# A change to a kernel

A Trainium2 kernel in Tile. Each change is traced through the code before it is run; then its result is given, and at the end why.

## The inputs

From the reference program:

~~~python
D_MODEL = 1024
BATCH = 1
SEQ = 512
DEPTH = 1
N_HEADS = 8
HEAD_DIM = 64
V_DIM = 2 * HEAD_DIM
QK_WIDTH = N_HEADS * 2 * HEAD_DIM
ATTN_WIDTH = N_HEADS * V_DIM
LRU_WIDTH = D_MODEL
LRU_BLOCKS = 8
LRU_BLOCK = LRU_WIDTH // LRU_BLOCKS
CONV_WIDTH = 4
LRU_C = 8.0
D_FF = 4 * D_MODEL
N_BUCKETS = 32
MAX_DISTANCE = 128
Q_BLOCK = 128
EPS = 1e-6
IN_WIDTH = 3 * QK_WIDTH // 2 * 0 + QK_WIDTH + QK_WIDTH + ATTN_WIDTH + 2 * LRU_WIDTH + 2 * D_MODEL
kernel_name = 'hybrid_diffattn_rglru_gated_block'
_drawn_inputs = setup_inputs
def setup_inputs(seed: int = 0) -> dict:
    key = jax.random.key(seed)
    ks = jax.random.split(key, 24)
    f32 = jnp.float32
    nrm = lambda k, shape, scale: jax.random.normal(k, shape, f32) * scale
    gain = lambda k, shape: 1.0 + 0.05 * jax.random.normal(k, shape, f32)
    x = jax.random.normal(ks[0], (BATCH, SEQ, D_MODEL), f32)
    u = jax.random.uniform(ks[15], (DEPTH, LRU_WIDTH), f32, minval=0.9, maxval=0.999)
    a0 = u ** (1.0 / LRU_C)
    lru_lambda = jnp.log(a0) - jnp.log1p(-a0)
    return {
        'x': x,
        'norm_mix_g': gain(ks[1], (DEPTH, D_MODEL)),
        'w_in': nrm(ks[2], (DEPTH, D_MODEL, IN_WIDTH), D_MODEL ** -0.5),
        'q_norm_g': gain(ks[3], (DEPTH, HEAD_DIM)),
        'k_norm_g': gain(ks[4], (DEPTH, HEAD_DIM)),
        'lambda_q1': nrm(ks[5], (DEPTH, HEAD_DIM), 0.1),
        'lambda_k1': nrm(ks[6], (DEPTH, HEAD_DIM), 0.1),
        'lambda_q2': nrm(ks[7], (DEPTH, HEAD_DIM), 0.1),
        'lambda_k2': nrm(ks[8], (DEPTH, HEAD_DIM), 0.1),
        'subln_g': gain(ks[9], (DEPTH, V_DIM)),
        'conv_w': nrm(ks[10], (DEPTH, CONV_WIDTH, LRU_WIDTH), CONV_WIDTH ** -0.5),
        'conv_b': nrm(ks[11], (DEPTH, LRU_WIDTH), 0.02),
        'w_rg_a': nrm(ks[12], (DEPTH, LRU_BLOCKS, LRU_BLOCK, LRU_BLOCK), LRU_BLOCK ** -0.5),
        'b_rg_a': nrm(ks[13], (DEPTH, LRU_BLOCKS, LRU_BLOCK), 0.02),
        'w_rg_x': nrm(ks[14], (DEPTH, LRU_BLOCKS, LRU_BLOCK, LRU_BLOCK), LRU_BLOCK ** -0.5),
        'b_rg_x': nrm(ks[16], (DEPTH, LRU_BLOCKS, LRU_BLOCK), 0.02),
        'lru_lambda': lru_lambda,
        'w_proj_attn': nrm(ks[17], (DEPTH, ATTN_WIDTH, D_MODEL), ATTN_WIDTH ** -0.5),
        'w_proj_rnn': nrm(ks[18], (DEPTH, LRU_WIDTH, D_MODEL), LRU_WIDTH ** -0.5),
        'w_out': nrm(ks[19], (DEPTH, D_MODEL, D_MODEL), D_MODEL ** -0.5),
        'norm_mlp_g': gain(ks[20], (DEPTH, D_MODEL)),
        'w_up': nrm(ks[21], (DEPTH, D_MODEL, D_FF), D_MODEL ** -0.5),
        'w_down': nrm(ks[22], (DEPTH, D_FF, D_MODEL), D_FF ** -0.5),
        'rel_bias': nrm(ks[23], (N_BUCKETS, N_HEADS), 0.5),
    }
def setup_inputs(seed=0):
    import zlib
    import numpy as np
    out = dict(_drawn_inputs(seed))
    spreads = {}
    factors = {'k_norm_g': 2.701, 'lambda_q1': 64.0, 'lambda_k2': 3.396, 'b_rg_a': 64.0, 'b_rg_x': 39.255}
    for name, (base, spread) in spreads.items():
        noise = np.random.default_rng([zlib.crc32(name.encode()), seed]).standard_normal(out[name].shape)
        drawn = base * np.exp(spread * noise) if base else spread * noise
        out[name] = __import__('jax').numpy.asarray(drawn.astype(out[name].dtype))
    for name, factor in factors.items():
        out[name] = (out[name] * factor).astype(out[name].dtype)
    return out
~~~

## The kernel

This version passes the check below. Parts that the changes do not touch are left out, as marked.

~~~python
import math
from contextlib import ExitStack
import numpy as np
import concourse.bass as bass
import concourse.tile as tile
from concourse import mybir
from concourse.masks import make_identity
from concourse._compat import with_exitstack
F32 = mybir.dt.float32
F32R = mybir.dt.float32r
I32 = mybir.dt.int32
AF = mybir.ActivationFunctionType
# ... lines 13 to 15 left out
P = 128
S = 512
DM = 1024
NT = S // P
KT = DM // P
# ... lines 21 to 27 left out
C_CW, C_CB, C_BA, C_BX, C_LM, C_QG, C_KG, C_SG, C_G1, C_G2 = 0, 32, 40, 48, 56, 64, 65, 66, 67, 75
NSM = 83
@with_exitstack
def tile_block(ctx: ExitStack, tc: tile.TileContext, x, w_in, w_rga, w_rgx, w_pa, w_pr, w_o,
               w_up, w_dn, rel_bias, smalls, lamv, onehot, out):
    nc = tc.nc
    cp = ctx.enter_context(tc.tile_pool(name="cp", bufs=1))
    dp = ctx.enter_context(tc.tile_pool(name="dp", bufs=1, space=bass.MemoryType.DRAM))
    wp = ctx.enter_context(tc.tile_pool(name="wp", bufs=3))
    hp = ctx.enter_context(tc.tile_pool(name="hp", bufs=1))
    sm = ctx.enter_context(tc.tile_pool(name="sm", bufs=4))
    es_ps = ExitStack()
    def psum_pool(name):
        es_ps.close()
        return es_ps.enter_context(tc.tile_pool(name=name, bufs=1, space=bass.MemoryType.PSUM, reuse_waits="tile"))
# ... lines 43 to 51 left out
                ins = f(*a, **k)
                i = ins.ins if hasattr(ins, "ins") else ins
                if self.engine in last:
                    tc.add_manual_dep(i, last[self.engine], ORDER, reason="order")
                last[self.engine] = i.name
                return ins
            return go
    V, A, G, T = InOrder(nc.vector), InOrder(nc.scalar), InOrder(nc.gpsimd), nc.tensor
    def psum(tag):
        return pp.tile([P, 512], F32, tag=tag, name=tag, bufs=nb[tag])
    slots = [4]
# ... lines 63 to 69 stand in the diff
            return self
# ... lines 71 to 81 stand in the diff
            assert pool or slots[0] > 0
            slots[0] -= 0 if pool else 1
            self.fetch()
            n = len(self.units)
            raw, a = self.raw[n], self.reqs[n][1]
            hi, lo = ((pool or wp).tile([P, a, 1024 // a], F32R, tag=t, name=t, bufs=2 if pool else 4) for t in ("whi", "wlo"))
            A.copy(hi, raw)
            V.tensor_tensor(out=lo, in0=raw, in1=hi.bitcast(F32), op=ALU.subtract)
            self.raw[n] = None
            self.units.append((hi, lo))
            self.fetch()
        def pump(self):
            if slots[0] > 0 and len(self.units) < min(len(self.reqs), self.pos + self.ahead):
                self.cast()
        def get(self):
            if len(self.units) == self.pos:
                self.cast()
            self.pos += 1
            return self.units[self.pos - 1]
        def free(self):
            slots[0] += 1
    def mm3(o, l, r, first, last):
        T.matmul(o, l[0], r[0], start=first, stop=False)
        T.matmul(o, l[0], r[1], start=False, stop=False)
        T.matmul(o, l[1], r[0], start=False, stop=last)
    def split(hi, lo, src, scale=None):
        if scale is None:
            A.copy(hi, src)
            V.tensor_tensor(out=lo, in0=src, in1=hi.bitcast(F32), op=ALU.subtract)
        else:
            A.activation(hi, src, AF.Copy, scale=scale)
            V.scalar_tensor_tensor(out=lo, in0=src, scalar=scale, in1=hi.bitcast(F32), op0=ALU.mult, op1=ALU.subtract)
    def cols_proj(ws, acts, done, by_col=False, nu=2):
        kn = 4 * nu
        going.append(1)
        if by_col:
            us, ps = [ws.get() for _ in range(nu)], []
            for c in range(2):
                cs = slice(c * P, (c + 1) * P)
                ps.append(psum("acc"))
                for k in range(kn):
                    hi, lo = us[k // 4]
                    mm3(ps[c], (hi[:, k % 4, cs], lo[:, k % 4, cs]), acts(k), k == 0, k == kn - 1)
                    if k % 4 == 3:
                        if c == 1:
                            ws.free()
                        else:
                            ws.pump()
                        if c + k == kn:
                            done(ps)
# ... lines 132 to 135 left out
        for u in range(nu):
            hi, lo = ws.get()
            for k in range(4):
                kk = 4 * u + k
                r = acts(kk)
                for c in range(2):
                    cs = slice(c * P, (c + 1) * P)
                    mm3(ps[c], (hi[:, k, cs], lo[:, k, cs]), r, kk == 0, kk == kn - 1)
                if k == 3:
                    ws.free()
                if kk == kn - 1:
                    done(ps)
                    going.pop()
                ws.pump()
                yield 1.3
    def run(g):
        for _ in g:
            pass
    owed, going = [0.0], []
    def fill_in(filler, amount):
        owed[0] += amount
        while owed[0] > 0:
            got = next(filler, None)
            if got is None:
                owed[0] = 0.0
                break
# ... lines 162 to 168 left out
    G.memset(ones, 1.0)
    warm = cp.tile([P, 1], F32, name="warm")
    A.activation(warm, ones, AF.Tanh)
    mhalf = cp.tile([P, 16], F32, name="mhalf")
    G.memset(mhalf, -0.5)
    def rstd_of(dst, ss, n, width):
        t = sm.tile([P, width], F32, tag="ms", name="ms")
        V.tensor_scalar(out=t, in0=ss, scalar1=1.0 / n, scalar2=EPS, op0=ALU.mult, op1=ALU.add)
        G.tensor_tensor(out=dst, in0=t, in1=mhalf[:, :width], op=ALU.pow)
    hT = hp.tile([P, 2, KT, S], F32R, tag="hT", name="hT")
    hT = [hT[:, j] for j in range(2)]
    smt = cp.tile([P, NSM], F32, name="smt")
# ... lines 181 to 185 left out
    def tok_proj(bank, ws, t):
# ... lines 187 to 192 left out
        wa.pump()
# ... lines 194 to 198 left out
            wa.cols(w_in, o + 256 * j)
    wa.cols(w_in, OGA + 768)
    for j in range(4):
        wa.cols(w_in, OGR + 256 * j)
    for j in range(4):
        wa.cols(w_pa, 256 * j)
    wb = Weights(1, 1)
    for j in range(4):
        wb.cols(w_in, OX + 256 * j).cols(w_in, OG + 256 * j)
    for j in range(4):
        wb.cols(w_pr, 256 * j)
# ... lines 210 to 217 stand in the diff
    def weight_sums():
# ... lines 219 to 236 stand in the diff
        ws_owed[0] += amount
        while ws_owed[0] >= 1.0:
            ws_owed[0] -= 1.0
            next(ws_gen, None)
    R, aT, mT = [None] * KT, [None] * NH, [None] * KT
    tgr, tga = [None] * KT, [None] * KT
    es_act = ExitStack()
    actp = es_act.enter_context(tc.tile_pool(name="actp", bufs=16, side="right", reuse_waits="tile"))
    def unit(name, dt=F32R):
        return actp.tile([P, 2, S], dt, tag="unit", name=name)
    def gate_out(dst, j, ps, rb=None):
        u = unit("gate", F32)
        for c in range(2):
            src = ps[c]
            if rb is not None:
                src = u[:, c, :]
                V.tensor_tensor(out=src, in0=ps[c], in1=rb, op=ALU.mult)
            A.activation(u[:, c, :], src, AF.Tanh, scale=0.5)
            dst[2 * j + c] = u[:, c, :]
    with tc.tile_pool(name="p1", bufs=1) as p1:
        on = p1.tile([P, P], F32, name="on")
        G.memset(on, 1.0)
# ... lines 259 to 261 left out
        for n in range(16):
            T.matmul(pw[:, :256], zero[:, :P], zero, start=True, stop=True)
        ssq = p1.tile([P, S], F32, name="ssq")
        xT = p1.tile([P, KT, S], F32, name="xT")
        hu = [p1.tile([P, KT, S], F32R, name=f"hu{z}", tag=f"hu{z}") for z in range(2)]
        raws = [[(wp if u else p1).tile([P, 4, 256], F32, name="wraw", tag="wraw", bufs=2) for u in range(2)] for z in range(2)]
        pieces = ((0, 1), (1, 2), (2, 4), (4, 6), (6, 8))
        for k0, k1 in pieces:
            nc.sync.dma_start(xT[:, k0:k1, :], x[k0 * P:k1 * P, :].rearrange("(k p) s -> p k s", p=P))
            if k0 == 0:
                nc.sync.dma_start(smt, smalls)
            for z in range(2):
                c0 = 256 * (k0 % 4)
                nc.sync.dma_start(raws[z][k0 // 4][:, k0 % 4:(k1 - 1) % 4 + 1, :],
                                  w_in[k0 // 4, OGA // 256 + z][:, c0:c0 + 256 * (k1 - k0)].rearrange("p (k c) -> p k c", c=256))
        wa.fetch()
        ws = [[[wp.tile([P, 4, 256], F32R, tag=t, name=t, bufs=4) for t in ("whi", "wlo")] for u in range(2)] for z in range(2)]
        ps = [[psum("at"), psum("at")] for z in range(2)]
        for k0, k1 in pieces:
            u, kk = k0 // 4, slice(k0 % 4, (k1 - 1) % 4 + 1)
            for k in range(k0, k1):
                split(hu[0][:, k, :], hu[1][:, k, :], xT[:, k, :], smt[:, C_G1 + k:C_G1 + k + 1])
                if k == k0:
                    for z in range(2):
                        split(ws[z][u][0][:, kk, :], ws[z][u][1][:, kk, :], raws[z][u][:, kk, :])
            for k in range(k0, k1):
                sq = ssq if k == 0 else p1.tile([P, S], F32, tag="sq", name="sq", bufs=2)
                A.activation(sq, xT[:, k, :], AF.Square)
                if k:
                    V.tensor_tensor(out=ssq, in0=ssq, in1=sq, op=ALU.add)
# ... lines 292 to 299 left out
        slots[0] = 2
        wa.cast()
        pr = psum("at")
        for t in range(NT):
            T.matmul(pr[:, t:t + 1], ssq[:, t * P:(t + 1) * P], ones, start=True, stop=True)
        rs = sm.tile([P, NT], F32, tag="rs4", name="rs4")
        rstd_of(rs, pr[:, :NT], DM, NT)
        dg = p1.tile([P, S], F32, name="dg", tag="sq", bufs=2)
        for t in range(NT):
            A.activation(dg[:, t * P:(t + 1) * P], ident, AF.Copy, scale=rs[:, t:t + 1])
        two(6)
        wa.cast()
        rb = p1.tile([P, S], F32, name="rb")
        gu = cols_proj(wa, lambda k: (hu[0][:, k, :], hu[1][:, k, :]), lambda ps: gate_out(tga, 2, ps, rb))
        pb = psum("acc")
        T.matmul(pb, on, dg, start=True, stop=True)
        V.tensor_copy(rb, pb)
        two(7)
        slots[0] += 2
        for k in range(KT + 1):
            if k < KT:
                V.tensor_tensor(out=xT[:, k, :], in0=xT[:, k, :], in1=rb, op=ALU.mult)
            if k > 0:
                split(hT[0][:, k - 1, :], hT[1][:, k - 1, :], xT[:, k - 1, :], smt[:, C_G1 + k - 1:C_G1 + k])
                next(gu)
        wa.pump()
# ... lines 326 to 328 left out
    V.tensor_scalar(out=qg, in0=smt[:, C_QG:C_QG + 1], scalar1=0.125, scalar2=None, op0=ALU.mult)
    kg = smt[:, C_KG:C_KG + 1]
    sg = cp.tile([P, 1], F32, name="sg")
    V.tensor_scalar(out=sg, in0=smt[:, C_SG:C_SG + 1], scalar1=1.0 - LAMBDA_INIT, scalar2=None, op0=ALU.mult)
    hb = cp.tile([P, 16], F32, name="hb")
    V.tensor_scalar(out=hb, in0=smt[:, C_BA:C_BA + 16], scalar1=0.5, scalar2=None, op0=ALU.mult)
    lneg = cp.tile([P, 1], F32, name="lneg")
    sp = cp.tile([P, 2, KT], F32, name="sp")
    tdram = dp.tile([NH, TW], F32, name="tdram")
    trep = [dp.tile([1, P * TW], F32, name=f"trep{h}", tag=f"trep{h}") for h in range(NH)]
    rdram = dp.tile([NH, S], F32, name="rdram")
    es_at = ExitStack()
    wk = es_at.enter_context(tc.tile_pool(name="wk", bufs=1, reuse_waits="tile"))
    toep = [wk.tile([P, S], F32, tag=f"toep{h}", name=f"toep{h}") for h in range(NH)]
    PT = []
    for half in range(2):
        PT.append([wk.tile([P, 2 + 2 * half, 256], F32R, name=f"pt{half}{z}", tag=f"pt{half}{z}") for z in range(2)])
        for z in range(2):
            G.memset(PT[half][z][:, 1 + 2 * half, 0:P].bitcast(F32), 0.0)
    def work(name):
        return wk.tile([P, S], F32, tag="pe", name=name, bufs=5)
    def bias_table():
        parts = ((0, 512), (512, 128))
        ohs = []
        for c0, n in parts:
            o = work("oh")
            nc.sync.dma_start(o[:64, :n], onehot[:, c0:c0 + n])
            ohs.append(o)
        rb = sm.tile([64, 32], F32, name="rbt", tag="rbt", bufs=1)
        G.memset(rb, 0.0)
        G.memset(rb[32:33, :], MASKED)
        nc.sync.dma_start(rb[0:NBUCKET, 0:NH], rel_bias)
        yield
        for (c0, n), o in zip(parts, ohs):
            ps = psum("at")
            T.matmul(ps[:32, :n], rb, o[:64, :n], start=True, stop=True)
            tb = work("tb")
            V.tensor_copy(tb[:32, :n], ps[:32, :n])
            nc.sync.dma_start(tdram[:, c0:c0 + n], tb[:NH, :n])
        yield
        for h in range(NH):
            nc.sync.dma_start(trep[h].rearrange("o (r y) -> o r y", r=P),
                              tdram[h:h + 1, :].rearrange("h (o y) -> h o y", o=1).broadcast_to([1, P, TW]))
            yield
            t0 = trep[h][0:1, :]
            nc.sync.dma_start(toep[h], bass.AP(tensor=t0.tensor, offset=t0.offset + 127, ap=[[TW - 1, P], [1, S]]))
    def lam_diff(lt):
        lv = lt[:, :256].rearrange("p (a b c) -> p a b c", a=2, b=2)
        pv = lt[:, 256:384].rearrange("p (a c) -> p a c", a=2)
        V.tensor_tensor(out=pv, in0=lv[:, :, 0, :], in1=lv[:, :, 1, :], op=ALU.mult)
        t2 = lambda n: sm.tile([P, 2], F32, name=n, tag=n, bufs=1)
        ls, le = t2("ls"), t2("le")
        V.tensor_reduce(out=ls, in_=pv, axis=AX.X, op=ALU.add)
        A.activation(le, ls, AF.Exp)
        V.scalar_tensor_tensor(out=lneg, in0=le[:, 1:2], scalar=-LAMBDA_INIT, in1=le[:, 0:1], op0=ALU.add, op1=ALU.subtract)
    def softplus():
        lam = smt[:, C_LM:C_LM + KT]
        t8 = lambda n: sm.tile([P, KT], F32, name=n, tag=n, bufs=1)
        ab, e, den, s, s2, po, tmp, mx = (t8(n) for n in ("ab", "e", "den", "s", "s2", "po", "tmp", "mxl"))
        V.tensor_scalar(out=mx, in0=lam, scalar1=-1.0, scalar2=0.0, op0=ALU.mult, op1=ALU.max)
        V.memset(po, 1.0 / 17.0)
        A.activation(ab, lam, AF.Abs)
        A.activation(e, ab, AF.Exp, scale=-1.0)
        yield
        V.tensor_scalar(out=den, in0=e, scalar1=2.0, scalar2=None, op0=ALU.add)
# ... lines 394 to 396 left out
        V.tensor_tensor(out=s, in0=e, in1=tmp, op=ALU.mult)
        yield
        V.tensor_tensor(out=s2, in0=s, in1=s, op=ALU.mult)
# ... lines 400 to 405 left out
        V.tensor_tensor(out=tmp, in0=po, in1=s, op=ALU.mult)
        yield
        V.scalar_tensor_tensor(out=den, in0=tmp, scalar=2.0, in1=mx, op0=ALU.mult, op1=ALU.add)
        yield
        V.tensor_scalar(out=sp[:, 0, :], in0=den, scalar1=-4.0, scalar2=None, op0=ALU.mult)
        V.tensor_scalar(out=sp[:, 1, :], in0=den, scalar1=2.0, scalar2=None, op0=ALU.mult)
        yield
    def qkv_pair(j, qk, v):
# ... lines 414 to 432 left out
        def turn(qi, qn, gsc, hh):
            ps = psum("at")
            for t in range(NT):
                c0 = 256 * (t % 2) + P * hh
                T.transpose(out=ps[:, t * P:(t + 1) * P], in_=qn[t // 2][:, c0:c0 + P], identity=ident)
# ... lines 438 to 443 left out
        for o, qi, gsc in ((OQ, 0, qg), (OK_, 1, kg), (OV, None, None)):
            for t, cost in enumerate(proj(o, banks[o])):
                half.append(None)
# ... lines 447 to 449 left out
                if t % 2 == 1:
# ... lines 451 to 453 left out
                    else:
                        vt = wk.tile([P, 2, 2, 256], F32R, tag="v", name="v", bufs=4)
                        split(vt[:, 0], vt[:, 1], b.rearrange("p (t c) -> p t c", t=2))
                        v.append(vt)
                if pend and t >= 2:
                    turn(*pend.pop(0))
                    cost += 0.45
                yield cost
# ... lines 462 to 467 left out
    def attention(fills, qks, vs, pads):
# ... lines 469 to 471 left out
        def logits(s):
# ... lines 473 to 477 left out
            for a, (x0, y0) in enumerate(((0, 0), (0, 1), (1, 0))):
                for c in range(2):
                    r = slice(64 * c, 64 * c + 64)
                    T.matmul(lg[c][:, :N], qT[r, x0, i * P:(i + 1) * P], kT[r, y0, :N], start=a == 0, stop=a == 2)
            st[s] = lg
        def soft_a(s):
# ... lines 484 to 487 left out
            pe = [work("pe") for _ in range(2)]
            for c in range(2):
                V.tensor_tensor_reduce(out=pe[c][:, :n], in0=lg[c][:, :n], in1=toep[h][:, 384 - P * i:512], scale=1.0,
                                       scalar=-3e38, op0=ALU.add, op1=ALU.max, accum_out=mx[:, c:c + 1])
            nm = sm.tile([P, 2], F32, tag="nm", name="nm")
            V.tensor_scalar(out=nm, in0=mx, scalar1=-1.0, scalar2=None, op0=ALU.mult)
            sums = sm.tile([P, 2], F32, tag="sums", name="sums")
            for c in range(2):
                A.activation(pe[c][:, :n], pe[c][:, :n], AF.Exp, bias=nm[:, c:c + 1], accum_out=sums[:, c:c + 1])
            st[s] = pe, sums
        def soft_b(s):
# ... lines 499 to 501 left out
            V.reciprocal(rc, sums)
            r2 = sm.tile([P, 1], F32, tag="r2", name="r2")
            V.tensor_scalar(out=r2, in0=rc[:, 1:2], scalar1=lneg, scalar2=None, op0=ALU.mult)
            V.tensor_scalar(out=pe[0][:, :n], in0=pe[0][:, :n], scalar1=rc[:, 0:1], scalar2=None, op0=ALU.mult)
            V.scalar_tensor_tensor(out=pe[0][:, :n], in0=pe[1][:, :n], scalar=r2, in1=pe[0][:, :n], op0=ALU.mult, op1=ALU.add)
            st[s] = pe[0]
        def turn(s):
            i = s % NT
            tp = psum("at")
            for b in range(i + 1):
                T.transpose(out=tp[:, b * P:(b + 1) * P], in_=st[s][:, b * P:(b + 1) * P], identity=ident)
# ... lines 513 to 528 left out
        def post_a(h):
            o = st["av", h]
            of = wk.tile([P, S], F32, tag="of", name="of", bufs=2)
            sq = wk.tile([P, S], F32, tag="osq", name="osq")
            A.copy(of, o)
            A.activation(sq, o, AF.Square)
            st["of", h] = of, sq
        def post_b(h):
            of, sq = st["of", h]
            ps = psum("at")
            for t in range(NT):
                T.matmul(ps[:, t:t + 1], sq[:, t * P:(t + 1) * P], ones, start=True, stop=True)
            rs = sm.tile([P, NT], F32, tag="rs4", name="rs4")
            rstd_of(rs, ps[:, :NT], P, NT)
            G.dma_start(rdram[h, :].rearrange("(p t) -> p t", p=P), rs)
        def post_c(h):
            rb_ = wk.tile([P, S], F32, tag="osq", name="rb")
            G.dma_start(rb_, rdram[h:h + 1, :].broadcast_to([P, S]))
            st["rb", h] = rb_
        def post_d(h):
            of = st["of", h][0]
            ov = of.rearrange("e (t p) -> e p t", t=NT)
            V.tensor_tensor(out=ov, in0=ov, in1=st["rb", h].rearrange("e (p t) -> e p t", t=NT), op=ALU.mult)
            aT[h] = unit("aT")
            split(aT[h][:, 0, :], aT[h][:, 1, :], of, sg)
        acts = {}
        def at(step, f, *a):
            acts.setdefault(step, []).append((f, a))
# ... lines 557 to 570 left out
        for step in sorted(acts):
            j = step // (2 * NT)
            if step >= 37:
                wb.pump()
            if step == 30:
                wa.ahead = wa.raws = 1
            if step == 36:
                wb.fetch()
            if step % (2 * NT) == 0 and j < NH // 2:
                run(fills[j])
                owed[0] = 0.0
            while step == NT * NH + 6 and going:
                next(ga)
            for f, a in sorted(acts[step], key=lambda z: order.index(z[0])):
# ... lines 585 to 591 stand in the diff
        def w2(name, dt=F32, bufs=2):
            return rp.tile([P, S], dt, tag=name, name=name, bufs=bufs)
        graw = rp.tile([P, 2, 2, P], F32, tag="graw", name="graw")
        for z, wsrc in enumerate((w_rga, w_rgx)):
            nc.sync.dma_start(graw[:, z], wsrc[2 * j:2 * j + 2].rearrange("n e f -> e n f"))
        gw = [rp.tile([P, 2, 2, P], F32R, tag=f"gw{z}", name=f"gw{z}") for z in range(2)]
        c1 = math.sqrt(2.0 / math.pi)
        d = [dict() for _ in range(2)]
        both = range(2)
        cw = lambda tap, c: smt[:, C_CW + 8 * tap + 2 * j + c:C_CW + 8 * tap + 2 * j + c + 1]
        def conv(px):
            def head():
                split(gw[0], gw[1], graw)
                for c in both:
                    t = 2 * j + c
                    d[c]["xc"] = w2("xc")
                    A.activation(d[c]["xc"], px[c], AF.Identity, scale=cw(3, c), bias=smt[:, C_CB + t:C_CB + t + 1])
            def tap(n):
                sh = 3 - n
                for c in both:
                    xc = d[c]["xc"]
                    V.scalar_tensor_tensor(out=xc[:, sh:], in0=px[c][:, :S - sh], scalar=cw(n, c), in1=xc[:, sh:], op0=ALU.mult, op1=ALU.add)
            def tail():
                for c in both:
                    d[c]["x2"] = w2("xh", F32R), w2("xl", F32R)
                    split(*d[c]["x2"], d[c]["xc"])
            return [head] + [lambda n=n: tap(n) for n in range(3)] + [tail]
        def gelu(pg):
            def a():
                for c in both:
                    d[c]["q"] = w2("q")
                    A.activation(d[c]["q"], pg[c], AF.Square)
                for c in both:
                    V.tensor_scalar(out=d[c]["q"], in0=d[c]["q"], scalar1=0.044715 * c1, scalar2=c1, op0=ALU.mult, op1=ALU.add)
            def b():
                for c in both:
                    V.tensor_tensor(out=d[c]["q"], in0=pg[c], in1=d[c]["q"], op=ALU.mult)
                for c in both:
                    A.activation(d[c]["q"], d[c]["q"], AF.Tanh)
            def e():
                for c in both:
                    V.scalar_tensor_tensor(out=d[c]["q"], in0=d[c]["q"], scalar=1.0, in1=pg[c], op0=ALU.add, op1=ALU.mult)
            return [a, b, e]
        def gates():
            for c in both:
                t = 2 * j + c
                th = []
                for z in range(2):
                    ps = psum("at")
                    mm3(ps, (gw[0][:, z, c, :], gw[1][:, z, c, :]), d[c]["x2"], True, True)
                    tt = w2(f"tt{z}")
                    A.activation(tt, ps, AF.Tanh, scale=0.5, bias=hb[:, 8 * z + t:8 * z + t + 1])
                    th.append(tt)
                d[c]["th"] = th
                ae = d[c]["ae"] = w2("ae")
                A.activation(ae, th[0], AF.Exp, scale=sp[:, 0, t:t + 1], bias=sp[:, 0, t:t + 1])
                A.activation(th[0], th[0], AF.Tanh, scale=sp[:, 1, t:t + 1], bias=sp[:, 1, t:t + 1])
        def lru():
            def a():
                for c in both:
                    w, ae = d[c]["th"][0], d[c]["ae"]
                    V.scalar_tensor_tensor(out=w, in0=ae, scalar=1.0, in1=w, op0=ALU.add, op1=ALU.mult)
            def b():
                for c in both:
                    w, ae = d[c]["th"][0], d[c]["ae"]
                    V.scalar_tensor_tensor(out=ae, in0=w, scalar=2.0, in1=w, op0=ALU.subtract, op1=ALU.mult)
                for c in both:
                    A.activation(d[c]["ae"], d[c]["ae"], AF.Sqrt, scale=-0.25)
            def e():
                for c in both:
                    V.scalar_tensor_tensor(out=d[c]["th"][1], in0=d[c]["th"][1], scalar=1.0, in1=d[c]["xc"], op0=ALU.add, op1=ALU.mult)
            def f():
                for c in both:
                    w = d[c]["th"][0]
                    A.activation(w, w, AF.Identity, scale=-1.0, bias=ones)
            def g():
                for c in both:
                    V.tensor_tensor(out=d[c]["th"][1], in0=d[c]["th"][1], in1=d[c]["ae"], op=ALU.mult)
            def h():
                for c in both:
                    V.tensor_tensor_scan(out=d[c]["ae"], data0=d[c]["th"][0], data1=d[c]["th"][1], initial=0.0, op0=ALU.mult, op1=ALU.add)
            def i():
                for c in both:
                    V.scalar_tensor_tensor(out=d[c]["q"], in0=d[c]["q"], scalar=0.5, in1=d[c]["ae"], op0=ALU.mult, op1=ALU.mult)
            def k():
                for c in both:
                    t = 2 * j + c
                    R[t] = rp.tile([P, 2, S], F32R, tag="R", name="R", bufs=8)
# ... lines 680 to 682 left out
    def gate(dst, js):
        for j in js:
            yield from cols_proj(wa, h_act, lambda ps: gate_out(dst, j, ps), nb["at"] == 5)
    def y_attn():
        for j in range(4):
            def done(ps, j=j):
                for c in range(2):
                    d = tga[2 * j + c]
                    V.scalar_tensor_tensor(out=d, in0=d, scalar=1.0, in1=ps[c], op0=ALU.add, op1=ALU.mult)
            yield from cols_proj(wa, lambda k: (aT[k][:, 0, :], aT[k][:, 1, :]), done)
    def y_rnn(mh):
        for j in range(4):
            def done(ps, j=j):
                for c in range(2):
                    t = 2 * j + c
                    m = tgr[t]
                    V.scalar_tensor_tensor(out=m, in0=m, scalar=1.0, in1=ps[c], op0=ALU.add, op1=ALU.mult)
                    V.tensor_tensor(out=m, in0=m, in1=tga[t], op=ALU.add)
                    mT[t] = mh[0][:, t, :], mh[1][:, t, :]
                    split(mT[t][0], mT[t][1], m, 0.5)
            yield from cols_proj(wb, lambda k: (R[k][:, 0, :], R[k][:, 1, :]), done)
# ... lines 704 to 707 left out
    nc.sync.dma_start(lt[:, :256].rearrange("p (a b c) -> p a b c", a=2, b=2),
                      lamv.rearrange("(o a b c) -> o a b c", o=1, a=2, b=2).broadcast_to([P, 2, 2, 64]))
    spg = softplus()
    qks, vs = [{} for _ in range(4)], [[] for _ in range(4)]
    attention([qkv_pair(j, qks[j], vs[j]) for j in range(4)] + [ga], qks, vs, [3.6] * 4 + [2.8])
    while going:
        next(ga)
    wb.pump()
    es_at.close()
    pp = psum_pool("ppb")
    nb = {"acc": 6, "at": 2}
    with tc.tile_pool(name="rp", bufs=1, reuse_waits="tile") as rp:
        fill = chain(ga, y_attn())
# ... lines 721 to 727 stand in the diff
                spare[0] -= 1
                side.pop(0)()
            spare[0] = min(spare[0], 1)
        keep = []
        pend = None
        for j in range(4):
            conv, gelu, gates, lru = rnn_chunk(j, rp)
            for n, cost in enumerate(cols_proj(wb, h_act, keep.append)):
                if pend and n == 2:
                    pend[0]()
                    side.extend(pend[1]())
                    pend = None
                tick(cost)
            side[:0] = conv(keep.pop())
            for cost in cols_proj(wb, h_act, keep.append):
                tick(cost)
            side.extend(gelu(keep.pop()))
            pend = gates, lru
        tick(2.6)
        pend[0]()
        side.extend(pend[1]())
        wa.ahead = 2
        while side:
            tick(4.0)
        run(fill)
        wb.ahead, wb.raws = 3, 2
# ... lines 754 to 760 stand in the diff
    fin = ctx.enter_context(tc.tile_pool(name="fin", bufs=1, reuse_waits="tile"))
    x2 = fin.tile([P, KT, S], F32, name="x2")
    for k in range(0, KT, 2):
# ... lines 764 to 770 stand in the diff
    ssq = scratch[:, 1, :]
    RAW, SUM = slice(0, 3), slice(3, 7)
    FORM = {"M1": 0, "M4": 1, "M2": 2, "M7": 3, "M5": 4, "M6": 5, "M3": 6}
    def hi_part(dst, src):
        A.copy(dst[:, 0], src)
# ... lines 776 to 800 stand in the diff
            for c in range(2):
                t = 2 * j + c
                sq = ssq if t == 0 else scratch[:, 2 + t % 2, :]
                A.activation(sq, x2[:, t, :], AF.Square)
                if t:
# ... lines 806 to 811 stand in the diff
            v = DU.index((kind, ch, 0))
            every = range(4)
            if kind == "down" or ch == 0:
# ... lines 815 to 829 stand in the diff
        while freed[0] < len(ops) and ops[freed[0]] in finished:
            freed[0] += 1
            wb.free()
    clk, due = [0.0], []
    def later(us, f):
        due.append((clk[0] + us, f))
    def tick(us):
        clk[0] += us
        for d in sorted(due, key=lambda d: d[0]):
            if d[0] <= clk[0]:
                due.remove(d)
                d[1]()
    two = lambda b: b.rearrange("p (u s) -> p u s", u=2)
    us, acts = [None, None], {}
    STEP = 2.83
    WHEN = ((1.1 * STEP, 2.1 * STEP, 1.1 * STEP, 2.1 * STEP, 3.1 * STEP, 3.1 * STEP, 4.1 * STEP),
            (0.0, STEP + 0.1, 0.0, STEP + 0.1, STEP + 1.5, STEP + 0.1, STEP + 3.0))
# ... lines 847 to 882 stand in the diff
                later(w[4 + 2 * k], lambda o=o, i=i: lo_part(o, i))
    def relu2(f):
        A.activation(f, f, AF.Relu)
        A.activation(f, f, AF.Square)
    def down_out(v, p, X, Y, Z):
        ch, m = DU[v][1:]
        part = lambda c, h: x2[:, 4 * m + 2 * c:4 * m + 2 * c + 2, 256 * h:256 * h + 256]
        for q, ps, c, h, op in (("M1", Y, 0, 0, ALU.add), ("M2", X, 0, 0, ALU.add), ("M6", Y, 1, 0, None), ("M5", Z, 1, 1, ALU.add),
                                ("M7", Y, 1, 1, None), ("M3", Z, 1, 0, ALU.add), ("M4", Y, 0, 1, ALU.add)):
            if q == p:
                o = part(c, h)
                if op is None:
                    V.tensor_tensor(out=o, in0=o, in1=ps, op=ALU.subtract)
                else:
                    V.tensor_tensor(out=o, in0=ps, in1=o, op=op)
                if ch == 3 and p in ("M2", "M7", "M3", "M4"):
                    s = slice(256 * h, 256 * h + 256)
                    V.tensor_tensor(out=o, in0=o, in1=r2[:, s].rearrange("p (o s) -> p o s", o=1).broadcast_to([P, 2, 256]), op=ALU.mult)
                    t = 4 * m + 2 * c
                    nc.sync.dma_start(out[t * P:(t + 2) * P, s].rearrange("(u p) s -> p u s", p=P), o)
    def norm2():
        s2 = fin.tile([P, 2, S], F32R, tag="fs", name="s2")
        split(s2[:, 0], s2[:, 1], ssq)
# ... lines 906 to 924 stand in the diff
    for s, (v, p, pairs) in enumerate(steps):
        kind, ch, m = DU[v]
        if v not in banks:
            banks[v] = [psum("acc") for _ in range(3)]
# ... lines 929 to 940 stand in the diff
        for u in range(2):
            for n, i in enumerate(pairs):
                a = src[i // 2]
                for e, (l, r) in enumerate(((hi, 0), (hi, 1), (lo, 0))):
                    T.matmul(b[:, 256 * u:256 * u + 256], l[:, i, P * u:P * u + P], a[:, r, f, i % 2],
                             start=p in ("M1", "M2", "M5") and k == n == u == e == 0, stop=k + n == 3 and e == 2, skip_group_check=True)
        if seen[v, p] == 4:
            finish((v, p))
            (up_out if kind == "up" else down_out)(v, p, two(X), two(Y), two(Z))
        tick(STEP * len(pairs) / 4)
        if s == 9:
            norm2()
        prep(0.4)
# ... lines 954 to 964 left out
def kernel(**inputs):
# ... lines 966 to 976 left out
    ins = dict(x=g["x"][0].T, w_in=tiled(g["w_in"][0]), w_rga=g["w_rg_a"][0], w_rgx=g["w_rg_x"][0], w_pa=tiled(g["w_proj_attn"][0]),
# ... lines 978 to 981 left out
    for name, a in ins.items():
        a = np.ascontiguousarray(a)
        arrays[f"in_{name}_dram"] = a
        args.append(nc.dram_tensor(f"in_{name}_dram", a.shape, mybir.dt.from_np(a.dtype), kind="ExternalInput").ap())
    args.append(nc.dram_tensor("out_0_dram", (DM, S), F32, kind="ExternalOutput").ap())
# ... lines 987 to 989 left out
    return r.results[0]["out_0_dram"].T.reshape(1, S, DM)
~~~

## The check

Each version is built for the chip and then run in the instruction-level simulator with its race detector on. The run must end, and the outputs must be finite and agree with the reference within bounds. A version can fail by a data race, a semaphore race, a deadlock, NaN or inf, wrong values, a read of memory that it has not written, or a refusal by the build. The simulator fills memory that was never written with NaN and refuses most reads of bytes that still belong to an earlier tile. Tile gives a tile its slot at its first write; tiles of one tag take their slots in the order in which the code first writes them, while other ready work may be reordered; a deadlock over slots is found when the kernel is built.

## Change 1, to the kernel above

~~~diff
--- before.py
+++ after.py
@@ -63,7 +63,7 @@
     class Weights:
         def __init__(self, ahead, raws):
             self.reqs, self.raw, self.units = [], [], []
-            self.pos, self.done, self.ahead, self.raws, self.extra = 0, 0, ahead, raws, None
+            self.pos, self.done, self.ahead, self.raws = 0, 0, ahead, raws
         def cols(self, w, c0, k0=0, n=KT):
             for k0 in range(k0, k0 + n, 4):
                 self.reqs.append((w[k0 // 4, c0 // 256], 4))
@@ -71,11 +71,7 @@
         def fetch(self):
             while len(self.raw) < min(len(self.reqs), len(self.units) + self.raws):
                 src, a = self.reqs[len(self.raw)]
-                n = len(self.raw)
-                if self.extra is None or n % 3 < 2:
-                    raw = wp.tile([P, a, 1024 // a], F32, tag="wraw", name="wraw", bufs=2)
-                else:
-                    raw = self.extra.tile([P, a, 1024 // a], F32, tag="wrax", name="wraw")
+                raw = wp.tile([P, a, 1024 // a], F32, tag="wraw", name="wraw", bufs=2)
                 nc.sync.dma_start(raw, src.rearrange("p (k c) -> p k c", k=a))
                 self.raw.append(raw)
         def cast(self, pool=None):
@@ -210,8 +206,8 @@
     for j in range(4):
         wb.cols(w_o, 256 * j)
     DU = [(kind, ch, m) for ch in range(4) for kind in ("up", "down") for m in range(2)]
-    sums13 = [dp.tile([2, P, 1024], F32, name=f"ta{v}", tag=f"ta{v}") for v in range(16)]
-    sums42 = [dp.tile([2, P, 1024], F32, name=f"tb{v}", tag=f"tb{v}") for v in range(16)]
+    UP = [v for v in range(16) if DU[v][0] == "up"]
+    sums13, sums42 = ({v: dp.tile([2, P, 1024], F32, name=f"t{z}{v}", tag=f"t{z}{v}") for v in UP} for z in "ab")
     def blocks(v):
         kind, ch, m = DU[v]
         return (w_up if kind == "up" else w_dn)[2 * ch + m].rearrange("a b p c -> (a b) p c")
@@ -219,18 +215,18 @@
         def init(v):
             A.dma_start(sums13[v], blocks(v)[0:4:3])
             A.dma_start(sums42[v], blocks(v)[2:4])
-        init(0)
-        for n in range(18):
-            if n + 1 < 16:
-                init(n + 1)
-            if n < 16:
-                G.dma_start(sums13[n], blocks(n)[1:2].broadcast_to([2, P, 1024]), accum_op=ALU.add, max_dma_last_dim=8192)
+        init(UP[0])
+        for n in range(10):
+            if n + 1 < 8:
+                init(UP[n + 1])
+            if n < 8:
+                G.dma_start(sums13[UP[n]], blocks(UP[n])[1:2].broadcast_to([2, P, 1024]), accum_op=ALU.add, max_dma_last_dim=8192)
                 yield
-            if 0 <= n - 1 < 16:
-                G.dma_start(sums42[n - 1][1], sums13[n - 1][0], accum_op=ALU.add, max_dma_last_dim=8192)
+            if 0 <= n - 1 < 8:
+                G.dma_start(sums42[UP[n - 1]][1], sums13[UP[n - 1]][0], accum_op=ALU.add, max_dma_last_dim=8192)
                 yield
             if 0 <= n - 2:
-                G.dma_start(sums42[n - 2][0], sums42[n - 2][1], accum_op=ALU.add, max_dma_last_dim=8192)
+                G.dma_start(sums42[UP[n - 2]][0], sums42[UP[n - 2]][1], accum_op=ALU.add, max_dma_last_dim=8192)
                 yield
     ws_gen, ws_owed = weight_sums(), [0.0]
     def prep(amount):
@@ -585,7 +581,7 @@
                 f(*a)
             next(bt, None)
             next(spg, None)
-            prep(0.75)
+            prep(0.5)
             if step < NT * NH + 6:
                 fill_in(fills[min(j + 1, NH // 2)], pads[min(j, NH // 2)])
     def rnn_chunk(j, rp):
@@ -721,7 +717,7 @@
         side = []
         spare = [0]
         def tick(cost):
-            prep(0.16 * cost)
+            prep(0.08 * cost)
             fill_in(fill, cost * 0.35)
             spare[0] += 1
             while side and spare[0] > 0:
@@ -754,7 +750,7 @@
         mh = hp.tile([P, 2, KT, S], F32R, tag="hT", name="mT")
         mh = [mh[:, j] for j in range(2)]
         for _ in y_rnn(mh):
-            prep(0.21)
+            prep(0.15)
     es_act.close()
     pp = psum_pool("ppc")
     nb = {"acc": 8}
@@ -764,7 +760,6 @@
         nc.sync.dma_start(x2[:, k:k + 2, :], x[k * P:(k + 2) * P, :].rearrange("(k p) s -> p k s", p=P))
     onesr = fin.tile([P, P], F32R, name="onesr")
     r2 = fin.tile([P, S], F32, name="r2")
-    msq = fin.tile([P, S], F32, name="msq")
     scratch = fin.tile([P, 6, S], F32, tag="us", name="scratch")
     V.memset(scratch[:, 0, :P], 1.0)
     V.tensor_copy(onesr, scratch[:, 0, :P])
@@ -776,25 +771,33 @@
     def lo_part(dst, src):
         V.tensor_tensor(out=dst[:, 1], in0=src, in1=dst[:, 0].bitcast(F32), op=ALU.subtract)
     def act_sums(f, fs):
-        V.tensor_tensor(out=fs[:, 0:2], in0=f[:, 0:2], in1=f[:, 1:3], op=ALU.subtract)
-        V.tensor_tensor(out=fs[:, 2], in0=fs[:, 1], in1=f[:, 0], op=ALU.subtract)
-        V.tensor_tensor(out=fs[:, 3], in0=f[:, 3], in1=fs[:, 2], op=ALU.add)
+        V.tensor_tensor(out=fs[:, 1], in0=f[1], in1=f[2], op=ALU.subtract)
+        V.tensor_tensor(out=fs[:, 0], in0=f[0], in1=f[1], op=ALU.subtract)
+        V.tensor_tensor(out=fs[:, 2], in0=fs[:, 1], in1=f[0], op=ALU.subtract)
+        V.tensor_tensor(out=fs[:, 3], in0=f[3], in1=fs[:, 2], op=ALU.add)
+    def form_tile():
+        return (fin.tile([P, 2, 256], F32, tag="f0", name="f0", bufs=2), fin.tile([P, 3, 2, 256], F32, tag="fa", name="fa"))
     h2s = [fin.tile([P, 2, 7, 2, 256], F32R, tag=f"h2s{j}", name=f"h2s{j}") for j in range(2)]
     owing = []
     def merged(j):
         def done(ps):
-            f = fin.tile([P, 4, 2, 256], F32, tag="fa", name="h2f", bufs=2)[:, :, 0, :]
+            f0, f1 = form_tile()
             d = h2s[j // 2][:, :, :, j % 2, :]
+            f = f0[:, 0, :], f1[:, 0, 0, :], f1[:, 1, 0, :], f1[:, 2, 0, :]
             for c in range(2):
                 t = 2 * j + c
                 V.tensor_tensor(out=x2[:, t, :], in0=ps[c], in1=x2[:, t, :], op=ALU.add)
-                dst = f[:, 0:2] if c == 0 else f[:, 3:1:-1]
-                A.activation(dst, x2[:, t, :].rearrange("p (h s) -> p h s", h=2), AF.Copy, scale=smt[:, C_G2 + t:C_G2 + t + 1])
+                g2 = smt[:, C_G2 + t:C_G2 + t + 1]
+                if c == 0:
+                    for h in range(2):
+                        A.activation(f[h], x2[:, t, 256 * h:256 * h + 256], AF.Copy, scale=g2)
+                else:
+                    A.activation(f1[:, 2:0:-1, 0, :], x2[:, t, :].rearrange("p (h s) -> p h s", h=2), AF.Copy, scale=g2)
             fs = fin.tile([P, 4, 2, 256], F32, tag="fs", name="h2fs")[:, :, 0, :]
-            for src, dst in ((f[:, 0:4:2], d[:, :, 0:2]), (f[:, 3:4], d[:, :, 2:3])):
+            for src, dst in ((f[0], d[:, :, 0]), (f1[:, 1:3, 0, :], d[:, :, 1:3])):
                 hi_part(dst, src)
             act_sums(f, fs)
-            for src, dst in ((f[:, 0:4:2], d[:, :, 0:2]), (f[:, 3:4], d[:, :, 2:3])):
+            for src, dst in ((f[0], d[:, :, 0]), (f1[:, 1:3, 0, :], d[:, :, 1:3])):
                 lo_part(dst, src)
             hi_part(d[:, :, SUM], fs)
             lo_part(d[:, :, SUM], fs)
@@ -806,6 +809,7 @@
                     owing.append(lambda sq=sq: V.tensor_tensor(out=ssq, in0=ssq, in1=sq, op=ALU.add))
         return cols_proj(wb, lambda k: mT[k], done)
     TAIL = ("M6", "M5", "M7", "M3", "M4")
+    ORD = ("M1", "M5", "M6", "M2", "M7", "M3", "M4")
     steps = []
     for ch in range(4):
         for kind in ("up", "down"):
@@ -815,15 +819,82 @@
                 g, r = (range(2), range(2, 4)) if kind == "down" else (range(3), range(3, 4))
                 steps += [(v, "M1", g), (v, "M2", g), (v, "M5", g), (v + 1, "M1", g), (v, "M1", r), (v, "M2", r), (v + 1, "M1", r)]
                 steps += [(v, p, r if p == "M5" else every) for p in TAIL]
-                steps += [(v + 1, p, every) for p in ("M2",) + TAIL]
+                steps += [(v + 1, p, every) for p in ORD[1:]]
             else:
-                steps += [(u, p, every) for u in (v, v + 1) for p in ("M1", "M2") + TAIL]
+                steps += [(u, p, every) for u in (v, v + 1) for p in ORD]
     ops = list(dict.fromkeys((v, p) for v, p, _ in steps))
     number = {o: n for n, o in enumerate(ops)}
-    base = len(wb.reqs)
+    loads, need = [], []
     for v, p in ops:
-        b = blocks(v)
-        wb.reqs.append(({"M1": b[0], "M2": b[2], "M3": b[3], "M5": sums13[v][0], "M7": sums13[v][1], "M6": sums42[v][1], "M4": sums42[v][0]}[p], 4))
+        up, b = DU[v][0] == "up", blocks(v)
+        if up:
+            need.append(len(loads) + 1)
+            loads.append((v, p, {"M1": b[0], "M2": b[2], "M3": b[3], "M5": sums13[v][0], "M7": sums13[v][1], "M6": sums42[v][1], "M4": sums42[v][0]}[p]))
+        else:
+            for q, n in (("M1", 0), ("T", 1), ("M3", 3), ("M2", 2)):
+                if p == "M1":
+                    loads.append((v, q, b[n]))
+            need.append(None)
+    raw, dead, units = {}, set(), []
+    n_load, n_free = [0], [0]
+    EARLY = 3
+    def load():
+        while n_load[0] < len(loads) and n_load[0] < n_free[0] + 5:
+            n = n_load[0]
+            if n < EARLY or len(wb.raw) == len(wb.reqs):
+                v, p, src = loads[n]
+                t = fin.tile([P, 4, 256], F32, tag="rx", name="raw", bufs=3) if n % 5 < 3 else wp.tile([P, 4, 256], F32, tag="wraw", name="raw", bufs=2)
+                nc.sync.dma_start(t, src.rearrange("p (k c) -> p k c", k=4))
+                raw[v, p] = t
+                n_load[0] += 1
+            else:
+                break
+    def drop(v, p):
+        dead.add((v, p))
+        while n_free[0] < n_load[0] and loads[n_free[0]][:2] in dead:
+            n_free[0] += 1
+    def mcast():
+        n = len(units)
+        v, p = ops[n]
+        load()
+        up = DU[v][0] == "up"
+        slots[0] -= 1
+        def plus(x, y):
+            V.tensor_tensor(out=raw[v, x], in0=raw[v, x], in1=raw[v, y], op=ALU.add)
+        if not up:
+            if p == "M5":
+                plus("M1", "T")
+            elif p == "M6":
+                plus("M1", "M3")
+            elif p == "M7":
+                plus("T", "M3")
+        src = raw[v, p if up else {"M5": "M1", "M6": "M1", "M7": "T", "M4": "M2"}.get(p, p)]
+        hi, lo = (wp.tile([P, 4, 256], F32R, tag=t, name=t, bufs=4) for t in ("whi", "wlo"))
+        A.copy(hi, src)
+        V.tensor_tensor(out=lo, in0=src, in1=hi.bitcast(F32), op=ALU.subtract)
+        units.append((hi, lo))
+        if up:
+            drop(v, p)
+        else:
+            done = {q for w, q in ops[:n + 1] if w == v}
+            if p in ("M2", "M6") and {"M2", "M6"} <= done:
+                plus("M2", "M1")
+                drop(v, "M1")
+            elif p == "M7":
+                drop(v, "T")
+            elif p == "M3":
+                drop(v, "M3")
+            elif p == "M4":
+                drop(v, "M2")
+        load()
+    def can_cast():
+        n = len(units)
+        if n >= len(ops) or slots[0] <= 0:
+            return False
+        load()
+        v, p = ops[n]
+        want = (p,) if DU[v][0] == "up" else {"M1": ("M1",), "M2": ("M2",), "M5": ("M1", "T"), "M6": ("M1", "M3"), "M7": ("T", "M3"), "M3": ("M3",), "M4": ("M2",)}[p]
+        return all((v, q) in raw for q in want)
     finished, freed = set(), [0]
     def finish(o):
         finished.add(o)
@@ -847,36 +918,39 @@
     def up_out(v, p, X, Y, Z):
         m = DU[v][2]
         if p == "M1":
-            acts[v] = fin.tile([P, 4, 2, 256], F32, tag="fa", name="fa", bufs=2)
+            acts[v] = [fin.tile([P, 2, 256], F32, tag="f0", name="f0", bufs=2), None]
             us[m] = hp.tile([P, 2, 7, 2, 256], F32R, tag="hT", name="us0") if m == 0 else fin.tile([P, 2, 7, 2, 256], F32R, tag="us", name="us1")
-        f, d = acts[v], us[m]
+        elif acts[v][1] is None:
+            acts[v][1] = fin.tile([P, 3, 2, 256], F32, tag="fa", name="fa")
+        f0, f1 = acts[v]
+        d = us[m]
         if p == "M1":
-            A.copy(f[:, 0], Y)
+            A.copy(f0, Y)
         elif p == "M2":
-            V.tensor_tensor(out=f[:, 0], in0=X, in1=f[:, 0], op=ALU.add)
-            later(1.1 * STEP, lambda: relu2(f[:, 0]))
-            later(1.1 * STEP, lambda: hi_part(d[:, :, 0], f[:, 0]))
-            later(2.1 * STEP, lambda: lo_part(d[:, :, 0], f[:, 0]))
+            V.tensor_tensor(out=f0, in0=X, in1=f0, op=ALU.add)
+            later(1.1 * STEP, lambda: relu2(f0))
+            later(1.1 * STEP, lambda: hi_part(d[:, :, 0], f0))
+            later(2.1 * STEP, lambda: lo_part(d[:, :, 0], f0))
         elif p == "M6":
-            A.copy(f[:, 3], Y)
+            A.copy(f1[:, 2], Y)
         elif p == "M5":
-            A.copy(f[:, 2], Z)
+            A.copy(f1[:, 1], Z)
         elif p == "M7":
-            V.tensor_tensor(out=f[:, 2], in0=f[:, 2], in1=Y, op=ALU.subtract)
+            V.tensor_tensor(out=f1[:, 1], in0=f1[:, 1], in1=Y, op=ALU.subtract)
         elif p == "M3":
-            V.tensor_tensor(out=f[:, 3], in0=Z, in1=f[:, 3], op=ALU.subtract)
+            V.tensor_tensor(out=f1[:, 2], in0=Z, in1=f1[:, 2], op=ALU.subtract)
             if m == 1:
-                later(0.0, lambda: relu2(f[:, 2:4]))
+                later(0.0, lambda: relu2(f1[:, 1:3]))
         elif p == "M4":
-            A.activation(f[:, 1], Y, AF.Relu)
-            A.activation(f[:, 1], f[:, 1], AF.Square)
+            A.activation(f1[:, 0], Y, AF.Relu)
+            A.activation(f1[:, 0], f1[:, 0], AF.Square)
             if m == 0:
-                relu2(f[:, 2:4])
+                relu2(f1[:, 1:3])
             fs = fin.tile([P, 4, 2, 256], F32, tag="fs", name="fs")
             w = WHEN[m]
-            later(w[0], lambda: hi_part(d[:, :, 1:3], f[:, 2:4]))
-            later(w[1], lambda: lo_part(d[:, :, 1:3], f[:, 2:4]))
-            later(w[2], lambda: act_sums(f, fs))
+            later(w[0], lambda: hi_part(d[:, :, 1:3], f1[:, 1:3]))
+            later(w[1], lambda: lo_part(d[:, :, 1:3], f1[:, 1:3]))
+            later(w[2], lambda: act_sums((f0, f1[:, 0], f1[:, 1], f1[:, 2]), fs))
             for k in range(2):
                 i, o = fs[:, 2 * k:2 * k + 2], d[:, :, 3 + 2 * k:5 + 2 * k]
                 later(w[3 + 2 * k], lambda o=o, i=i: hi_part(o, i))
@@ -906,19 +980,21 @@
         ps = psum("acc")
         T.matmul(ps, onesr, s2[:, 0], start=True, stop=False)
         T.matmul(ps, onesr, s2[:, 1], start=False, stop=True)
-        m = msq
+        m = r2
         V.tensor_scalar(out=m, in0=ps, scalar1=1.0 / DM, scalar2=EPS, op0=ALU.mult, op1=ALU.add)
-        later(2.0, lambda: V.reciprocal(r2, m))
+        later(32.0, lambda: V.reciprocal(r2, m))
         for t in range(KT):
-            later(6.0 + 2.0 * t, lambda t=t: V.tensor_tensor(out=x2[:, t, :], in0=x2[:, t, :], in1=m, op=ALU.mult))
+            later(2.0 + 2.5 * t, lambda t=t: V.tensor_tensor(out=x2[:, t, :], in0=x2[:, t, :], in1=m, op=ALU.mult))
     for j in range(4):
         if j == 2:
             wb.raws = 2
         for n, _ in enumerate(merged(j)):
-            prep(0.3)
+            prep(0.15)
+            load()
             while owing and n == 1:
                 owing.pop(0)()
-    wb.raws, wb.ahead, wb.extra = 3, 4, fin
+            if j == 3 and len(wb.units) == len(wb.reqs) and can_cast():
+                mcast()
     while owing:
         owing.pop(0)()
     seen, banks = {}, {}
@@ -929,12 +1005,13 @@
         X, Y, Z = banks[v]
         b = {"M2": X, "M5": Z, "M3": Z}.get(p, Y)
         src = h2s if kind == "up" else us
-        wb.pos = number[v, p] + base
-        while len(wb.units) <= wb.pos:
-            wb.cast()
-        wb.pump()
-        wb.pump()
-        hi, lo = wb.units[wb.pos]
+        for _ in range(2):
+            if can_cast() and len(units) < number[v, p] + 4:
+                mcast()
+        while len(units) <= number[v, p]:
+            assert can_cast()
+            mcast()
+        hi, lo = units[number[v, p]]
         f = FORM[p]
         k = seen.get((v, p), 0)
         seen[v, p] = k + len(pairs)
~~~

### Trace

1. The hunks in order.
- `Weights`: `extra` and tag `wrax` go; every raw is `wraw` (wp, 2 slots).
- `sums13`/`sums42`: only for the 8 "up" indices.
- `weight_sums`: 10 trips over `UP`; `prep` rates lowered.
- `msq` removed.
- `act_sums`, `merged`, `up_out`: `fa` (4 forms, bufs=2) becomes `f0` (bufs=2) plus `fa` (3 forms, the 1 slot of `fin`).
- `ORD` reorders the products.
- `load`/`drop`/`mcast`/`can_cast`: tag `rx` (3 slots) plus `wraw`; "down" sums formed in place.
- `norm2`: `m = r2`, new delays.
- The final loops call `mcast`.

2. `weight_sums`. `UP` = 0,1,4,5,8,9,12,13; at n=9, `UP[7]` is in range. There are 24 yields, and each DMA is traced before its yield. `prep(0.5)` over at least 38 attention steps gives 19; the rnn ticks cost about 8·8·1.3·0.08 = 6.6. All 24 DMAs are therefore traced before `load()` reads a sum.

3. Space. Added: `rx` 3·4 = 12 KiB, `f0` 2·2 = 4, `fa` 6; total 22 KiB. Removed: `fa` 2·8 = 16, `msq` 2, `wrax` 4; total 22 KiB. `fin` does not grow.

4. `merged`. `f[0]`, `f[1]` take the halves of c=0. `f1[:, 2:0:-1, 0, :]` puts h=0 into `f[3]` and h=1 into `f[2]`, the same placement as `f[:, 3:1:-1]`. `d[:, :, 0]` gets `f[0]` and `d[:, :, 1:3]` gets `f[2]`, `f[3]`, so forms 0,1,2 are unchanged. `hi_part` writes `dst[:, 0]`, shape [P,256], matching `f[0]`. `fs[0] = f0-f1` and `fs[1] = f1-f2` equal the old paired subtract.

5. Which branch builds which steps? Lines 812 to 814 show `if kind == "down" or ch == 0:`. So `ORD` alone serves "up" with ch>0. For v=0 and every first "down" block, `ops` runs (v,M1),(v,M2),(v,M5),(v+1,M1),(v,M6),(v,M7),(v,M3),(v,M4), then v+1 in `ORD[1:]`.

6. The in-place sums. The old operands are M5=b0+b1, M7=b3+b1, M6=b3+b0+b1, M4=b2+M6. In `mcast`, `plus("M1","T")` at M5 gives b0+b1, `plus("M1","M3")` at M6 adds b3, and `plus("T","M3")` gives b1+b3. `plus("M2","M1")` runs once `{"M2","M6"} <= done`, after the `A.copy`/subtract that cast raw M2. M5 precedes M6 in both orders and M3 is never modified. The values agree.

7. PSUM under `ORD`. M1 starts Y, M5 starts Z and M2 starts X. Y continues M1, M6, M7, M4 and Z continues M5, M3, as under `TAIL`. In `down_out`, part (0,0) is final at M2 (after M1), (1,1) at M7 (after M5), (1,0) at M3 (after M6) and (0,1) at M4. Each output DMA follows its last add.

8. Can the load window starve `can_cast`? The loads are v0 0–7 mixed with (1,M1) at 3, v1 8–13, then v2: 14 M1, 15 T, 16 M3, 17 M2, and v3: 18 M1, 19 T, 20 M3, 21 M2. After all up casts `n_free`=14, so 14–18 load.
- (2,M1),(2,M2),(2,M5),(3,M1) find their raws.
- (2,M6) drops M1 and loads 19; (2,M7) loads 20; (2,M3) loads 21.
- (3,M5) needs 18 and 19; (3,M6) needs 20; (3,M2) needs 21. All are present.
- Load n reuses the slot of n-5 only once `n_load < n_free + 5` holds. Within `rx`, n=5 is the fourth tile and replaces 0; within `wraw`, 8 replaces 3.
- `n < EARLY` keeps `wraw` untouched until `wb` has fetched everything. After that the two `wraw` slots are released by `wb`'s last casts, in `merged(1)` and `merged(2)`.
The raw ring closes. The pattern repeats every 22 loads, and the window rule does not depend on the phase.

9. `whi`/`wlo` slots. `can_cast` tests `slots[0]`; frees come in `ops` order. In ch 0, g=range(3) and r=range(3,4). Steps 0–3 hold four units: (0,M1),(0,M2),(0,M5),(1,M1). Step 4 frees one and step 5 frees a second. Step 6 finishes (1,M1), which cannot be freed before (0,M5). Step 7, (0,M6), casts into a freed slot, and step 8 frees two. The `assert` holds, given 4 slots after `merged(3)` frees both units.

10. `norm2` with `m = r2`. The eight multiplies are traced at +2.0 to +19.5 µs and the in-place reciprocal at +32, so every read of `m` precedes the overwrite. The first `down_out` add to `x2` must follow the multiplies. After s=9 remain steps 10, 11 (v0 M3, M4) and six v1 steps, 8·2.83 = 22.6 > 19.5, and (2,M1) finishes later still. `r2` is first read at ch 3.

11. One slot of `fa`: when does v+1 first write it, and what still reads v's tile? `elif acts[v][1] is None` allocates at the first product of v+1 other than M1, which under `ORD` is M5, writing `A.copy(f1[:, 1], Z)` on ScalarE. Run v=0 with clock T at `up_out(0,"M4")`, and `WHEN[0]`: w0=1.1, w1=2.1, w2=1.1 STEP.
- After M4: `tick` brings the clock to T+1.0 STEP; nothing is due.
- (1,M1) was done at step 6, so the next step is (1,M5), `every`. Its `up_out` runs before its `tick`, at clock T+1.0. The new `fa` tile is written here on ScalarE.
- Only then does `tick` reach T+2.0 and trace `hi_part(d[:, :, 1:3], f1[:, 1:3])`, an `A.copy` reading v0's `fa`. `lo_part` follows at T+3.0.

12. Is that a cycle? The new tile needs the single slot, which is released after all accessors of v0's tile. One accessor is the later `A.copy` in `hi_part`. `A` is `InOrder(nc.scalar)`, and `tc.add_manual_dep(i, last[self.engine], ORDER, ...)` makes that copy follow the earlier-traced M5 copy. So the M5 copy waits for the slot, the slot waits for `hi_part`, and `hi_part` waits for the M5 copy. The old code had bufs=2. The old M2-first order would also not help, because allocation is at the first write. Lines 43 to 51 of `InOrder` are left out; the printed part adds the edge unconditionally once `last` holds the engine.

13. A pure-`ORD` pair, v=4,5: M4 at T, (5,M1) ticks to T+2.0, which traces `hi_part` and `act_sums`. (5,M5) writes the new tile at T+2.0, and `lo_part` (2.1 STEP, VectorE) comes next. No VectorE instruction that depends on the new tile precedes it, since M7 is later, so this pair closes. The fault is particular to ch 0.

14. Weighing. Steps 2 to 10 close. The cycle of step 12 is certain on every schedule, and a deadlock over slots is found at build, before any value is computed. The forecast is a deadlock: (1,M5)'s `A.copy` into the one-slot `fa` tile ordered ahead of v0's deferred `hi_part`.

Verdict before the run: it deadlocks (chance of passing: 12 in 100).

### Result

The version deadlocked.

~~~text
DeadlockException: Deadlock detected!
Tile raw_5923 (needed by I-5924, InstDMACopy from kernel.py::847) is waiting for a slot of tag 'wraw' of pool 'wp' (bufs=2); all of that tag's slots are held by raw_5777, raw_5783.
Tile fa_5877 (needed by I-5878, InstTensorCopy from kernel.py::52) is waiting for a slot of tag 'fa' (without tag= or offset=, a tile's tag is its name) of pool 'fin' (bufs=1); all of that tag's slots are held by fa_5676.
Tile raw_5889 (needed by I-5890, InstDMACopy from kernel.py::847) is waiting for a slot of tag 'rx' of pool 'fin' (bufs=3); all of that tag's slots are held by raw_5738, raw_5815, raw_5851.
If the tiles on a line above must be live at the same time, raise bufs= for their tag or give some of them another tag.
  line 1064, in kernel: with tile.TileContext(nc) as tc:
~~~

## Trying a fix

Steps 11 and 12 found this: fa_5877, written by I-5878, needs the one `fa` slot held by fa_5676, v0's tile. The `rx` and `wraw` waits follow, behind the blocked ScalarE copy. Every deferred reader must be traced before (1,M5), within one STEP.

~~~diff
--- before.py
+++ after.py
@@ -914,5 +914,5 @@
     us, acts = [None, None], {}
     STEP = 2.83
-    WHEN = ((1.1 * STEP, 2.1 * STEP, 1.1 * STEP, 2.1 * STEP, 3.1 * STEP, 3.1 * STEP, 4.1 * STEP),
+    WHEN = ((0.9 * STEP, 0.9 * STEP, 0.9 * STEP, 2.1 * STEP, 3.1 * STEP, 3.1 * STEP, 4.1 * STEP),
             (0.0, STEP + 0.1, 0.0, STEP + 0.1, STEP + 1.5, STEP + 0.1, STEP + 3.0))
     def up_out(v, p, X, Y, Z):
~~~

The tick after (0,M4) now traces `hi_part`, `lo_part` and `act_sums`, all readers of v0's `fa`, before (1,M5) writes the next tile. Equal due times keep that order, because the sort is stable. No space is added. `fs` still has its earlier users traced first, and the later reads of the sums keep their times. The remaining risk is a fault in the reordered products or in-place sums that the deadlock hid. Chance of passing: 85 in 100.

The patched version passed the check.

The run confirms that the cycle is gone and the reordered products and in-place sums pass; the patched version was not run on a chip. The patch cures the fault and gives up part of the staggering of the conversions of every "up" block with m=0, not only v0's, since `WHEN[0]` serves them all; step 13 finds no such cycle in the pairs with ch>0. "Every deferred reader must be traced before (1,M5)" holds for `hi_part` but is too strong for the others: by the code `act_sums` and `lo_part` could wait for the tick to T+2.0 STEP.

## Why change 1 failed

A tile takes its slot at its first write, and the slot is released only after every accessor of its holder. The first part is Tile's rule as the check states it. It turns into a cycle when an accessor is traced, on an engine kept in order, behind the write that waits for the slot. Before the change `fa` had `bufs=2`, so the next tile's first write did not need v0's slot.

On a chip. The build stops while the instructions are being ordered, so no program exists and nothing reaches a chip.

The trace in hindsight. Steps 11 and 12 decided it, by the real cause. False statements:

- Step 12, "The old M2-first order would also not help": M2 writes only `f0`. The first `fa` write would become M6 at T+2.0 STEP, after `hi_part` is traced, so by the code this cycle would not form.
- Step 9, "step 8 frees two": it frees three, namely (0,M5), (1,M1) and (0,M6). "Step 7, (0,M6), casts into a freed slot" is also false: `len(units) < number[v, p] + 4` lets that unit be cast already at step 5, into the slot that step 4 freed, and at step 7 no slot is free.
- Step 11, "nothing is due": `norm2`'s multiply at +4.5 is traced by that `tick`, which reaches +5.66. It does not touch `fa`.

Step 2's attention count and step 9's four slots rested on left-out lines. The patched version keeps the code of steps 2 to 10 and passes, which supports their outcomes in the simulator. Step 13's "particular to ch 0" was not run separately.

To carry over. When a tag loses slots and its readers are deferred, as here by `later`, find the first write of the tile that will reuse the slot, not its `tile()` call. Check on the traced clock that no reader of the old tile is ordered behind that write, either on the same in-order engine or through another engine's queue.
